# Moving most of the layer-0 feed-forward to the shared seven-product path, with earlier token blocks for layer 1 and right-side weight pools

A Trainium2 kernel in Tile, reviewed for correctness before it was run.

## The reference

~~~python
import math
import jax, jax.numpy as jnp
from jax import lax
import numpy as np
D_MODEL = 1024
BATCH = 1
SEQ = 1024
DEPTH = 2
N_A_LAYERS = DEPTH // 2
N_B_LAYERS = DEPTH - N_A_LAYERS
CONV_WIDTH = 31
N_HEADS = 16
HEAD_DIM = D_MODEL // N_HEADS
D_FF = 4 * D_MODEL
D_PLE = 256
Q_BLOCK = 128
EPS = 1e-6
NEG_BIG = -1e30
kernel_name = "yoco_conformer_fox_hybrid"
def rmsnorm(x, g):
    xf = x.astype(jnp.float32)
    y = xf * lax.rsqrt(jnp.mean(xf * xf, axis=-1, keepdims=True) + EPS)
    return (y * g.astype(jnp.float32)).astype(x.dtype)
def layernorm(x, g, b):
    xf = x.astype(jnp.float32)
    mu = jnp.mean(xf, axis=-1, keepdims=True)
    xc = xf - mu
    var = jnp.mean(xc * xc, axis=-1, keepdims=True)
    y = xc * lax.rsqrt(var + EPS)
    return (y * g.astype(jnp.float32) + b.astype(jnp.float32)).astype(x.dtype)
def conformer_conv(hn, w_pw1, b_pw1, w_dw, b_dw, ln_g, ln_b, w_pw2, b_pw2):
    u = hn @ w_pw1 + b_pw1
    a, g = jnp.split(u, 2, axis=-1)
    u = a * jax.nn.sigmoid(g)
    kern = w_dw[:, None, :].astype(u.dtype)
    u = lax.conv_general_dilated(
        u, kern, window_strides=(1,), padding=((CONV_WIDTH - 1, 0),),
        dimension_numbers=("NWC", "WIO", "NWC"),
        feature_group_count=D_MODEL) + b_dw
    u = layernorm(u, ln_g, ln_b)
    u = jax.nn.silu(u)
    return u @ w_pw2 + b_pw2
def shared_kv(h, kv_norm, w_kvf, b_f):
    B, S, _ = h.shape
    u = rmsnorm(h, kv_norm) @ w_kvf
    k = u[..., :D_MODEL].reshape(B, S, N_HEADS, HEAD_DIM)
    v = u[..., D_MODEL:2 * D_MODEL].reshape(B, S, N_HEADS, HEAD_DIM)
    f_logit = (u[..., 2 * D_MODEL:] + b_f).astype(jnp.float32)
    log_f = jax.nn.log_sigmoid(f_logit)
    c = jnp.cumsum(log_f, axis=1)
    return k, v, jnp.transpose(c, (0, 2, 1))
def fox_attention(hn, w_q, w_o, k, v, c_bhs):
    B, S, _ = hn.shape
    nb = S // Q_BLOCK
    q = (hn @ w_q).reshape(B, S, N_HEADS, HEAD_DIM) * (HEAD_DIM ** -0.5)
    qb = jnp.transpose(q.reshape(B, nb, Q_BLOCK, N_HEADS, HEAD_DIM), (1, 0, 2, 3, 4))
    cb = jnp.transpose(c_bhs.reshape(B, N_HEADS, nb, Q_BLOCK), (2, 0, 1, 3))
    k_pos = jnp.arange(S)
    def one_block(args):
        q_blk, c_blk, i = args
        s = jnp.einsum("bqhd,bkhd->bhqk", q_blk, k,
                       preferred_element_type=jnp.float32)
        bias = c_blk[:, :, :, None] - c_bhs[:, :, None, :]
        q_pos = i * Q_BLOCK + jnp.arange(Q_BLOCK)
        causal = k_pos[None, :] <= q_pos[:, None]
        s = jnp.where(causal, s + bias, NEG_BIG)
        pr = jax.nn.softmax(s, axis=-1)
        return jnp.einsum("bhqk,bkhd->bqhd", pr.astype(v.dtype), v)
    o = lax.map(one_block, (qb, cb, jnp.arange(nb)))
    o = jnp.transpose(o, (1, 0, 2, 3, 4)).reshape(B, S, D_MODEL)
    return o @ w_o
def setup_inputs(seed: int = 0) -> dict:
    key = jax.random.key(seed)
    ks = jax.random.split(key, 32)
    f32 = jnp.float32
    nrm = lambda k, shape, scale: (jax.random.normal(k, shape, f32) * scale)
    gain = lambda k, shape: 1.0 + 0.05 * jax.random.normal(k, shape, f32)
    D = D_MODEL
    x = jax.random.normal(ks[0], (BATCH, SEQ, D), f32)
    p = jax.random.normal(ks[1], (DEPTH, BATCH, SEQ, D_PLE), f32)
    mix_norm = gain(ks[2], (DEPTH, D))
    conv_w_pw1 = nrm(ks[3], (N_A_LAYERS, D, 2 * D), D ** -0.5)
    conv_b_pw1 = nrm(ks[4], (N_A_LAYERS, 2 * D), 0.02)
    conv_w_dw = nrm(ks[5], (N_A_LAYERS, CONV_WIDTH, D), CONV_WIDTH ** -0.5)
    conv_b_dw = nrm(ks[6], (N_A_LAYERS, D), 0.02)
    conv_ln_g = gain(ks[7], (N_A_LAYERS, D))
    conv_ln_b = nrm(ks[8], (N_A_LAYERS, D), 0.02)
    conv_w_pw2 = nrm(ks[9], (N_A_LAYERS, D, D), 0.5 * D ** -0.5)
    conv_b_pw2 = nrm(ks[10], (N_A_LAYERS, D), 0.02)
    kv_norm = gain(ks[11], (D,))
    w_kvf = jnp.concatenate([
        nrm(ks[12], (D, 2 * D), D ** -0.5),
        nrm(ks[13], (D, N_HEADS), 0.1 * D ** -0.5),
    ], axis=1)
    b_f = jax.random.uniform(ks[14], (N_HEADS,), f32, 1.0, 6.0)
    attn_w_q = nrm(ks[15], (N_B_LAYERS, D, D), D ** -0.5)
    attn_w_o = nrm(ks[16], (N_B_LAYERS, D, D), 0.5 * D ** -0.5)
    ffn_norm = gain(ks[17], (DEPTH, D))
    ffn_w1 = nrm(ks[18], (DEPTH, D, D_FF), D ** -0.5)
    ffn_w2 = nrm(ks[19], (DEPTH, D_FF, D), 0.5 * D_FF ** -0.5)
    ple_norm = gain(ks[20], (DEPTH, D))
    ple_w_gate = nrm(ks[21], (DEPTH, D, D), D ** -0.5)
    ple_w_proj = nrm(ks[22], (DEPTH, D_PLE, D), 0.5 * D_PLE ** -0.5)
    final_norm = gain(ks[23], (D,))
    return {"x": x, "p": p, "mix_norm": mix_norm,
            "conv_w_pw1": conv_w_pw1, "conv_b_pw1": conv_b_pw1,
            "conv_w_dw": conv_w_dw, "conv_b_dw": conv_b_dw,
            "conv_ln_g": conv_ln_g, "conv_ln_b": conv_ln_b,
            "conv_w_pw2": conv_w_pw2, "conv_b_pw2": conv_b_pw2,
            "kv_norm": kv_norm, "w_kvf": w_kvf, "b_f": b_f,
            "attn_w_q": attn_w_q, "attn_w_o": attn_w_o,
            "ffn_norm": ffn_norm, "ffn_w1": ffn_w1, "ffn_w2": ffn_w2,
            "ple_norm": ple_norm, "ple_w_gate": ple_w_gate, "ple_w_proj": ple_w_proj,
            "final_norm": final_norm}
def reference(x, p, mix_norm, conv_w_pw1, conv_b_pw1, conv_w_dw, conv_b_dw,
              conv_ln_g, conv_ln_b, conv_w_pw2, conv_b_pw2, kv_norm, w_kvf, b_f,
              attn_w_q, attn_w_o, ffn_norm, ffn_w1, ffn_w2, ple_norm, ple_w_gate,
              ple_w_proj, final_norm):
    h = x
    k = v = c_bhs = None
    for i in range(DEPTH):
        hn = rmsnorm(h, mix_norm[i])
        if i < N_A_LAYERS:
            h = h + conformer_conv(hn, conv_w_pw1[i], conv_b_pw1[i], conv_w_dw[i],
                                   conv_b_dw[i], conv_ln_g[i], conv_ln_b[i],
                                   conv_w_pw2[i], conv_b_pw2[i])
        else:
            j = i - N_A_LAYERS
            if j == 0:
                k, v, c_bhs = shared_kv(h, kv_norm, w_kvf, b_f)
            h = h + fox_attention(hn, attn_w_q[j], attn_w_o[j], k, v, c_bhs)
        hn = rmsnorm(h, ffn_norm[i])
        h = h + jnp.square(jax.nn.relu(hn @ ffn_w1[i])) @ ffn_w2[i]
        gate = jax.nn.sigmoid(rmsnorm(h, ple_norm[i]) @ ple_w_gate[i])
        h = h + gate * (p[i] @ ple_w_proj[i])
    return rmsnorm(h, final_norm)
_drawn_inputs = setup_inputs
def setup_inputs(seed=0):
    import zlib
    import numpy as np
    out = dict(_drawn_inputs(seed))
    spreads = {}
    factors = {'mix_norm': 3.218,
     'conv_b_pw1': 7.937,
     'conv_b_dw': 4.478,
     'conv_ln_g': 3.157,
     'conv_ln_b': 8.0,
     'conv_b_pw2': 2.761,
     'kv_norm': 6.634,
     'ple_norm': 8.0}
    for name, (base, spread) in spreads.items():
        noise = np.random.default_rng([zlib.crc32(name.encode()), seed]).standard_normal(out[name].shape)
        drawn = base * np.exp(spread * noise) if base else spread * noise
        out[name] = __import__('jax').numpy.asarray(drawn.astype(out[name].dtype))
    for name, factor in factors.items():
        out[name] = (out[name] * factor).astype(out[name].dtype)
    return out
~~~

## The kernel before

This version passed the check below.

Parts that the change does not touch are left out, as marked.

~~~python
import itertools
from contextlib import ExitStack
import numpy as np
import concourse.bass as bass
import concourse.tile as tile
from concourse import mybir
from concourse.masks import make_identity
F32 = mybir.dt.float32
F32R = mybir.dt.float32r
BF16 = mybir.dt.bfloat16
AF = mybir.ActivationFunctionType
ALU = mybir.AluOpType
PSUM = bass.MemoryType.PSUM
DRAM = bass.MemoryType.DRAM
P = 128
D = 1024
T = 1024
KT = D // P
HB = 512
NH = T // HB
FF = 4096
NCH = FF // D
NHEAD = 16
HD = 64
CW = 31
PAD = CW - 1
KP = 2
EPS = 1e-6
NEG = -1e30
VEC = {}
# ... lines 31 to 38 left out
NVEC = _off
ONPOOL = (6,)
KSPLIT = 5
LAG = 2
SPLIT0 = 4
URGENT = 4000
class K:
    def __init__(self, ctx, tc, a):
        self.ctx, self.tc, self.nc, self.a = ctx, tc, tc.nc, a
        nc = self.nc
        self.cp = ctx.enter_context(tc.tile_pool(name="cp", bufs=1))
        self.tp = ctx.enter_context(tc.tile_pool(name="tp", bufs=4))
        self.big = ctx.enter_context(tc.tile_pool(name="big", bufs=8))
        self.dr = ctx.enter_context(tc.tile_pool(name="dr", bufs=1, space=DRAM))
        self.vec = self.cp.tile([P, NVEC], F32, name="vec")
        nc.sync.dma_start(self.vec, a["vec"])
        self.ident = self.cp.tile([P, P], F32, name="ident")
        make_identity(nc, self.ident)
        self.ones = self.cp.tile([P, P], F32, name="ones")
        nc.vector.memset(self.ones, 1.0)
        self.meanm = self.cp.tile([P, P], F32, name="meanm")
        nc.vector.memset(self.meanm, 1.0 / D)
        self.mhalf = self.cp.tile([P, 4], F32, name="mhalf")
        nc.vector.memset(self.mhalf, -0.5)
        nc.scalar.activation(self.cp.tile([P, 1], F32, name="tbl"), self.mhalf[:, 0:1], AF.Sigmoid)
    def v(self, name, k=0):
        o, n = VEC[name]
        return self.vec[:, o + k : o + k + 1]
    def pool(self, ctx, name, bufs, space=None):
        kw = {} if space is None else {"space": space}
        return ctx.enter_context(self.tc.tile_pool(name=name, bufs=bufs, reuse_waits="tile", **kw))
    def work_pools(self, ctx, n, raw=2, t=4):
        self.wp, self.raws = self.pool(ctx, f"wp{n}", 3), raw
        self.tt = self.pool(ctx, f"tt{n}", t)
    def slot(self, shape, dt, name):
        return self.big.tile(shape, dt, name=name, tag="big")
    def tmp(self, name, dt=F32, cols=HB):
        return self.tt.tile([P, cols], dt, name=name, tag="t")
    def psum_pools(self, ctx, n, mm=6):
        self.mmp = self.pool(ctx, f"mmp{n}", mm, PSUM)
        self.stp, self.stt = self.pool(ctx, f"stp{n}", 2, PSUM), "st"
    def mm(self, name, cols=HB):
        return self.mmp.tile([P, cols], F32, name=name, tag="mm")
    def split(self, src, h, l, copy=None, sub=None):
        copy = copy or self.nc.scalar.copy
        sub = sub or self.nc.vector
        copy(h, src)
        sub.tensor_tensor(l, src, h.bitcast(F32), ALU.subtract)
    def panel(self, src, kt, name, gain=None, k0=0, width=P, sub=None, pool=None, tag=None):
        nc = self.nc
        if pool is None:
            raw = self.wp.tile([P, kt * width], F32, name=f"raw_{name}", tag="raw", bufs=self.raws)
        else:
            raw = pool.tile([P, kt * width], F32, name=f"raw_{name}", tag=tag)
        nc.sync.dma_start(raw, src)
        if gain is not None:
            r3 = raw.rearrange("p (k m) -> p k m", m=width)
# ... lines 96 to 98 left out
        wh = self.wp.tile([P, kt * width], F32R, name=f"wh_{name}", tag="wh")
        wl = self.wp.tile([P, kt * width], F32R, name=f"wl_{name}", tag="wl")
        self.split(raw, wh, wl, sub=sub)
        r = lambda t: t.rearrange("p (k m) -> p k m", m=width)
        return r(wh), r(wl)
    def mm3(self, ps, w, x, kt, k0=0, start=True, stop=True, more=False):
        wh, wl = w
        xh, xl = x
        for k in range(k0, kt):
            for n, (p, q) in enumerate(((wh, xh), (wh, xl), (wl, xh))):
# ... lines 109 to 112 left out
                )
    def linear(self, src, n, x, evac, name, kt=KT, sub=None, halves=(0, 1)):
        for j in range(n):
            w = self.panel(src[j], kt, f"{name}{j}", sub=sub)
# ... lines 117 to 120 left out
    def bcast(self, col, name):
        nc = self.nc
        with self.tc.high_priority(offset=URGENT):
            bc = self.stp.tile([P, HB], F32, name=f"bc_{name}", tag=self.stt)
# ... lines 125 to 130 left out
    def stile(self, name):
# ... lines 132 to 134 left out
        return self.sqp.tile([P, HB], F32, name=name, tag=self.sqt, bufs=bufs)
    def squares(self, xs, name):
        def sq(k):
            t = self.stile(f"sq_{name}_{k}")
            self.nc.scalar.activation(t, xs(k), AF.Square)
            return t
        return sq
    def rstd(self, xs, name, late=0, ahead=URGENT):
        nc = self.nc
        sq = self.squares(xs, name)
        ps = self.stp.tile([P, HB], F32, name=f"st_{name}", tag=self.stt)
        def reduce(x, first, last):
            with self.tc.high_priority(offset=ahead):
                for b in range(4):
# ... lines 149 to 159 left out
        with self.tc.high_priority(offset=URGENT):
            ms = self.tp.tile([P, 4], F32, name=f"ms_{name}", tag="ms", bufs=4)
            nc.vector.tensor_scalar(ms, ps[:, 0:4], EPS, None, ALU.add)
            r = self.tp.tile([P, 4], F32, name=f"r_{name}", tag="r", bufs=4)
            nc.gpsimd.tensor_tensor(r, ms, self.mhalf, ALU.pow)
        return r, self.bcast(r, name)
    def stats(self, hT, h, name, ahead=URGENT):
        r, ps = self.rstd(lambda k: hT[h][:, k, :], f"{name}{h}", ahead=ahead)
        bc = self.tp.tile([P, HB], F32, name=f"bs_{name}{h}", tag="bc", bufs=2)
        self.nc.scalar.copy(bc, ps)
        return r, bc
    def xpair(self, name, h, pool=None):
        pool = pool or self.big
        return tuple(
            pool.tile([P, KT, HB], F32R, name=f"{name}{q}{h}", tag="big") for q in "hl"
        )
    def operand(self, hT, h, gain, name, pool=None):
        nc = self.nc
        xh, xl = self.xpair(name, h, pool)
# ... lines 179 to 188 left out
        return xh, xl
    def normed(self, hT, gain, name, halves=(0, 1)):
        x = {h: self.operand(hT, h, gain, f"{name}x") for h in halves}
        s = {h: self.stats(hT, h, name) for h in halves}
# ... lines 193 to 203 left out
    def ple_proj(self, l, ahead):
        nc = self.nc
        out = self.dr.tile([KT, P, T], F32, name=f"proj{l}")
        pt = self.slot([P, 2, KP, T], F32R, f"pT{l}")
        for k in range(KP):
            with self.tc.high_priority(offset=ahead()):
                raw = self.wp.tile([P, T], F32, name=f"raw_p{l}{k}", tag="raw", bufs=self.raws)
                nc.sync.dma_start(raw, self.a["pT"][l, :, k * T : (k + 1) * T])
                self.split(raw, pt[:, 0, k, :], pt[:, 1, k, :])
        for j in range(KT):
# ... lines 214 to 217 left out
            for h in range(NH):
                s = slice(h * HB, (h + 1) * HB)
                with self.tc.high_priority(offset=ahead()):
                    ps = self.mm(f"ps_pj{l}{j}{h}")
                    self.mm3(ps, w, (pt[:, 0, :, s], pt[:, 1, :, s]), KP)
                    t = self.tmp(f"pj{l}{j}{h}") if h else self.cv.tile([P, HB], F32, name=f"pj{l}{j}{h}", tag="pj", bufs=2)
                    nc.scalar.copy(t, ps)
                    nc.sync.dma_start(out[j, :, s], t)
        return out
    def glu(self, hT, u, cs, halves, x, s):
        nc, a = self.nc, self.a
        for c in cs:
# ... lines 230 to 257 left out
    def taps(self, u, h, onpool=()):
        nc = self.nc
        y = self.slot([P, KT, HB], F32, f"y{h}")
        for c in range(KT):
# ... lines 262 to 264 left out
            if c in onpool:
                for j in range(CW):
                    m = self.cv.tile([P, HB], F32, name=f"cm{c}{j}{h}", tag="sq", bufs=2) if j else yc
# ... lines 268 to 271 left out
            acc = [self.yp.tile([P, HB], F32, name=f"ya{i}{c}{h}", tag=f"ya{i}") for i in (0, 1)]
# ... lines 273 to 283 left out
    def ln_silu(self, y, h):
# ... lines 285 to 290 left out
        bm = self.stp.tile([P, HB], F32, name=f"cs_m{h}", tag=self.stt)
        with self.tc.high_priority(offset=URGENT):
            nc.tensor.matmul(bm, self.meanm, acc, start=True, stop=True)
        for k in range(KT):
            nc.vector.tensor_tensor(yk(k), yk(k), bm, ALU.subtract)
# ... lines 296 to 303 left out
        for k in range(KT):
            self.split(yk(k), xh[:, k, :], xl[:, k, :], sub=self.subs[h] if k else None)
        return xh, xl
    def pw2(self, hT, x1, h):
        nc = self.nc
        def evac(j, h, ps):
            nc.vector.scalar_tensor_tensor(
                hT[h][:, j, :], ps, self.v("b_pw2", j), hT[h][:, j, :], ALU.add, ALU.add
            )
        self.linear(self.a["wpw2"], KT, {h: x1}, evac, f"pw2{h}", halves=(h,), sub=self.subs[h])
    def ffn(self, hT, l, halves=(0, 1), sub=None):
        nc = self.nc
        a = self.a
        tag = f"{l}{halves[0]}"
        x, s = self.normed(hT, f"ffn{l}", f"f{tag}", halves)
        for c in range(NCH):
            r = {h: self.xpair(f"r{l}{c}", h) for h in halves}
            def evac1(j, h, ps):
                t = self.tmp(f"fa{l}{c}{j}{h}")
                nc.vector.scalar_tensor_tensor(t, ps, 0.0, s[h][1], ALU.max, ALU.mult)
                rh, rl = r[h][0][:, j, :], r[h][1][:, j, :]
                nc.scalar.activation(t, t, AF.Square)
                self.split(t, rh, rl)
            def evac2(j, h, ps):
                nc.vector.tensor_tensor(hT[h][:, j, :], ps, hT[h][:, j, :], ALU.add)
            kw = dict(sub=sub, halves=halves)
            self.linear(a["wf1"][l, c * KT : (c + 1) * KT], KT, x, evac1, f"fa{tag}{c}", **kw)
            self.linear(a["wf2"][l, c], KT, r, evac2, f"fb{tag}{c}", **kw)
    def weight(self, A, t, p, name, pool, sub):
        nc = self.nc
        src = {1: A[0], 2: A[1], 4: A[3], 7: A[2]}.get(p, t)
        if p == 5:
            nc.vector.tensor_tensor(t, A[2], A[3], ALU.add)
        elif p == 6:
            nc.vector.tensor_tensor(t, t, A[0], ALU.subtract)
        elif p == 3:
            nc.vector.tensor_tensor(t, A[1], t, ALU.subtract)
        elif p == 7:
            nc.vector.tensor_tensor(A[2], A[0], A[2], ALU.subtract)
        w = pool.tile([P, 2, 2, HB], F32R, name=f"w{name}", tag="w", bufs=3)
        self.split(src, w[:, 0], w[:, 1], sub=sub)
        r = lambda v: v.rearrange("p (k m) -> p k m", m=P)
        return [(r(w[:, 0, n, :]), r(w[:, 1, n, :])) for n in range(2)]
    def norm4(self, dst, src, gain, k0, bc):
        for k in range(4):
            self.nc.vector.scalar_tensor_tensor(
                dst[:, k], src[:, k0 + k, :], self.v(gain, k0 + k), bc, ALU.mult, ALU.mult
            )
    def parts(self, src, xh, xl, sub=None):
        for q in range(2):
            s = slice(2 * q, 2 * q + 2)
            self.split(src[:, s], xh[:, s], xl[:, s], sub=sub)
        return xh, xl
    def diff(self, d, a, b):
        for q in range(2):
            s = slice(2 * q, 2 * q + 2)
            self.nc.vector.tensor_tensor(d[:, s], a[:, s], b[:, s], ALU.subtract)
    def block(self, name):
        return self.slot([P, 2, 4, HB], F32R, name)
    def tokens_first(self, hT, gain, name):
        hd = self.dr.tile([NH, P, KT * HB], F32, name=f"hd_{name}")
        self.nc.sync.dma_start(hd[0], hT[0].rearrange("p k t -> p (k t)"))
        bc = self.stats(hT, 0, name)[1]
        f = self.slot([P, 2, 4, HB], F32, f"z0{name}")
        x = {}
        for p, i in ((1, 0), (2, 1)):
            self.norm4(f[:, i], hT[0], gain, 4 * i, bc)
            t = self.block(f"x{name}{p}")
            x[p] = self.parts(f[:, i], t[:, 0], t[:, 1])
        return hT, x, f, hd, gain, name
    def tokens_rest(self, hT, x, f, hd, gain, name):
        nc = self.nc
        nc.sync.dma_start(hd[1], hT[1].rearrange("p k t -> p (k t)"))
        xd = self.dr.tile([P, 2, 4, HB], F32, name=f"xd_{name}")
        bc = self.stats(hT, 1, name)[1]
        g = self.slot([P, 2, 4, HB], F32, f"z1{name}")
        def new(p, src):
            t = self.block(f"x{name}{p}")
            x[p] = self.parts(src, t[:, 0], t[:, 1])
        def later():
            nc.sync.dma_start(xd[:, 0], x[2][0].bitcast(F32))
            nc.sync.dma_start(xd[:, 1], x[2][1].bitcast(F32))
            self.norm4(g[:, 1], hT[1], gain, 4, bc)
            self.diff(f[:, 0], g[:, 1], f[:, 0])
            new(6, f[:, 0])
            new(3, g[:, 1])
            self.diff(g[:, 0], g[:, 1], g[:, 0])
            self.diff(f[:, 1], f[:, 1], f[:, 0])
            new(7, g[:, 0])
            new(4, f[:, 1])
            t = self.block(f"x{name}2b")
            nc.sync.dma_start(t.bitcast(F32), xd)
            x[2] = (t[:, 0], t[:, 1])
        self.norm4(g[:, 0], hT[1], gain, 0, bc)
        self.diff(f[:, 0], g[:, 0], f[:, 0])
        new(5, f[:, 0])
        return later
    def seven(self, w, x, n, k4, name, done, order=(1, 2, 5, 6, 3, 7, 4), between=None):
        bank = {}
        for p in order:
            first = p in (1, 5, 2)
            chain = {1: 0, 6: 0, 7: 0, 4: 0, 5: 1, 3: 1, 2: 2}[p]
            xp = x(p)
            for i in range(n):
                if first:
                    bank[chain, i] = self.mm(f"ps{name}_{chain}{p}{i}")
                ps = bank[chain, i]
                self.mm3(ps, w(p, i), xp, k4, start=first, more=not first)
                done(p, i, ps)
            if between:
                between(p)
    def ffn_both(self, l, first):
        nc, a = self.nc, self.a
        rd = self.dr.tile([8, 16, P, HB], F32, name=f"rd{l}")
        with ExitStack() as c:
            self.mmp = self.stp = self.pool(c, f"mmf{l}", 8, PSUM)
            self.stt = "mm"
            self.sqp = None
            sp = self.pool(c, f"sw{l}", 2)
            wr = self.pool(c, f"wr{l}", 4)
            hT, x, _, hd, gain, name = first
            with ExitStack() as c1:
                self.tt = self.pool(c1, f"ev{l}", 16)
                raw = {}
                def load(g):
                    if g % 2:
                        t = self.slot([P, 4, 2, HB], F32, f"rwa{l}{g}")
                        raw[g] = [t[:, b] for b in range(4)]
                    else:
                        raw[g] = [wr.tile([P, 2, HB], F32, name=f"rwa{l}{g}{b}", tag="wr") for b in range(4)]
                    for b in range(4):
                        m, q = b // 2, b % 2
                        nc.sync.dma_start(
                            raw[g][b],
                            a["wf1"][l, 2 * g + 16 * m : 2 * g + 16 * m + 2, :, q * HB : (q + 1) * HB]
                            .rearrange("n p f -> p n f"),
                        )
                load(0)
                load(1)
                rest = []
                def between(p):
                    if p == 1:
                        rest.append(self.tokens_rest(*first))
                    elif p == 2:
                        rest[0]()
                self.ffn_in(l, (0, 1), raw, sp, x, rd, between)
                for g in range(2, 8):
                    load(g)
                    self.ffn_in(l, (g,), raw, sp, x, rd)
            with ExitStack() as c2:
                wq = self.pool(c2, f"wq{l}", 8)
                hT = []
                def load_h():
                    h = len(hT)
                    t = self.slot([P, KT, HB], F32, f"hTc{l}{h}")
                    nc.sync.dma_start(t.rearrange("p k t -> p (k t)"), hd[h])
                    hT.append(t)
                for c in range(4):
                    self.ffn_out(l, c, hT, load_h, wr, wq, sp, rd)
        return hT
    def ffn_in(self, l, gs, raw, sp, x, rd, between=None):
        nc = self.nc
        t = {g: sp.tile([P, 2, HB], F32, name=f"wt{l}{g}", tag="t") for g in gs}
        ws, c = {}, [{} for _ in range(2 * len(gs))]
        def w(p, i):
            g = gs[i // 2]
            if i % 2 == 0:
                sub = nc.vector if p in ((1, 2) if between else (5, 6, 7)) else nc.gpsimd
                ws[p, g] = self.weight(raw[g], t[g], p, f"a{l}{g}{p}", sp, sub)
            return ws[p, g][i % 2]
        def done(p, i, ps):
            d, k = c[i], 2 * gs[0] + i
            tt = lambda q: self.tmp(f"e{l}{k}{q}")
            ve = nc.vector.tensor_tensor
            def keep(q, t):
                nc.sync.dma_start(rd[q, k], t)
            def add(o):
                ve(o, ps, o, ALU.add)
                nc.vector.scalar_tensor_tensor(o, o, 0.0, o, ALU.max, ALU.mult)
                return o
            if p in (1, 5, 6):
                o = d[p] = tt(p)
                nc.scalar.copy(o, ps)
            elif p == 2:
                keep(1, add(d[1]))
            elif p == 3:
                o = add(d[6])
                t1 = d["t1"] = tt(8)
                ve(t1, o, d[1], ALU.subtract)
                keep(5, t1)
            elif p == 7:
                o = add(d[5])
                keep(3, o)
                t2 = d["t2"] = tt(9)
                ve(t2, o, d["t1"], ALU.subtract)
                keep(6, t2)
                ve(d[6], o, d[6], ALU.subtract)
                keep(7, d[6])
            else:
                o = tt(p)
                nc.scalar.activation(o, ps, AF.Relu)
                nc.scalar.activation(o, o, AF.Square)
                keep(2, o)
                t4 = tt(10)
                ve(t4, o, d["t2"], ALU.subtract)
                keep(4, t4)
        self.seven(w, lambda p: x[p], 2 * len(gs), 4, f"a{l}{gs[0]}", done, between=between)
    def ffn_out(self, l, c, hT, load_h, wr, wq, sp, rd):
        nc = self.nc
        raws, ts, ws = [[], []], [], {}
        for b in range(4):
            for q in range(2):
                pool, tag = (wq, "wq") if b > 1 else (wr, "wr")
                raw = pool.tile([P, 2, HB], F32, name=f"rwb{l}{c}{b}{q}", tag=tag)
                nc.sync.dma_start(raw, self.a["wf2s"][l, c, q, :, b].rearrange("p (n f) -> p n f", n=2))
                raws[q].append(raw)
        ts = [sp.tile([P, 2, HB], F32, name=f"wu{l}{c}{q}", tag="t") for q in range(2)]
        def w(p, j):
            q = j // 2
            if j % 2 == 0:
                ws[p, q] = self.weight(raws[q], ts[q], p, f"b{l}{c}{p}{q}", sp, nc.gpsimd)
            return ws[p, q][j % 2]
        def x(p):
            o = self.block(f"rx{l}{c}{p}")
            nc.sync.dma_start(o[:, 1].bitcast(F32), rd[p, 4 * c : 4 * c + 4].rearrange("k p t -> p k t"))
            self.parts(o[:, 1].bitcast(F32), o[:, 0], o[:, 1])
            if len(hT) < NH:
                load_h()
            return o[:, 0], o[:, 1]
        def done(p, j, ps):
            h, k = {1: (0, j), 2: (0, j), 5: (1, j + 4), 6: (1, j), 3: (1, j), 7: (1, j + 4), 4: (0, j + 4)}[p]
            o = hT[h][:, k, :]
            nc.vector.tensor_tensor(o, ps, o, ALU.add)
        order = (1, 5, 6, 3, 7, 2, 4) if c == 3 else (1, 2, 5, 6, 3, 7, 4)
        self.seven(w, x, 4, 4, f"b{l}{c}", done, order)
    def ple(self, hT, l, proj, apart=()):
        nc = self.nc
        x, s = self.normed(hT, f"ple{l}", f"g{l}", apart or (0, 1))
        def evac(j, h, ps):
            pj = self.tmp(f"lpj{l}{j}{h}")
            nc.sync.dma_start(pj, proj[j, :, h * HB : (h + 1) * HB])
            sg = self.tmp(f"gs{l}{j}{h}")
            nc.vector.tensor_tensor(sg, ps, s[h][1], ALU.mult)
            nc.scalar.activation(sg, sg, AF.Sigmoid)
            nc.vector.tensor_tensor(sg, sg, pj, ALU.mult)
            nc.vector.tensor_tensor(hT[h][:, j, :], hT[h][:, j, :], sg, ALU.add)
        for hs in [(h,) for h in apart] or [(0, 1)]:
            self.linear(self.a["wgate"][l], KT, x, evac, f"gt{l}{hs[0]}", halves=hs)
    def final(self, hT, order=(0, 1)):
        nc = self.nc
        out = self.a["out"].rearrange("p (h k t) -> p h k t", h=NH, k=KT)
        for h in order:
            r, bc = self.rstd(lambda k: hT[h][:, k, :], f"fin{h}", late=int(h == order[-1]))
            for k in range(KT):
                nc.vector.scalar_tensor_tensor(
                    hT[h][:, k, :], hT[h][:, k, :], self.v("fin", k), bc, ALU.mult, ALU.mult
                )
                if k % 2:
                    nc.sync.dma_start(out[:, h, k - 1 : k + 1, :], hT[h][:, k - 1 : k + 1, :])
    def first(self, hT):
        nc, tc = self.nc, self.tc
        self.subs = (nc.gpsimd, None)
        with ExitStack() as c1:
            self.work_pools(c1, 0)
            self.psum_pools(c1, 0, 4)
            with ExitStack() as c:
                self.cv = self.pool(c, "cv", 1)
                self.yp = self.pool(c, "yp", 1, PSUM)
                self.sqp = None
                self.wdw = self.cv.tile([P, KT, CW], F32, name="wdw")
                nc.sync.dma_start(self.wdw, self.a["wdw"].rearrange("p (k j) -> p k j", j=CW))
                u = []
                for i in range(KT):
                    t = self.cv.tile([P, PAD + T], F32, name=f"u{i}")
                    nc.vector.memset(t[:, 0:PAD], 0.0)
                    u.append(t)
                x, s = {}, {}
                self.glu(hT, u, range(KT), (0, 1), x, s)
                p0 = tc.cur_priority
                yA = self.taps(u, 0, ONPOOL)
                ahead = lambda: max(tc.cur_priority - p0 + 100, 1)
                pj0, pj1 = self.ple_proj(0, ahead), self.ple_proj(1, ahead)
                self.sqp, self.sqt = self.cv, "sq"
                with tc.high_priority(offset=1):
                    x1 = self.ln_silu(yA, 0)
                p0 = tc.cur_priority
                yB = self.taps(u, 1)
                back = tc.cur_priority - p0
            self.sqp = None
            with tc.high_priority(offset=back + 3000):
                self.pw2(hT, x1, 0)
                self.ffn(hT, 0, (0,), sub=nc.gpsimd)
            self.sqp, self.sqt = self.tp, "bc"
            x1 = self.ln_silu(yB, 1)
            self.pw2(hT, x1, 1)
            self.sqt, self.sqp = "sq", self.pool(c1, "sq0", 3)
            self.ffn(hT, 0, (1,))
            self.ple(hT, 0, pj0)
        return pj1
    def attention(self, hT):
        nc, tc, a = self.nc, self.tc, self.a
        hd = self.dr.tile([NH, P, KT * HB], F32, name="hd")
        for h in range(NH):
            nc.sync.dma_start(hd[h], hT[h].rearrange("p k t -> p (k t)"))
        cd = self.dr.tile([NHEAD, T], F32, name="cd")
        od = self.dr.tile([KT, P, T], F32, name="od")
        with ExitStack() as c2:
            self.work_pools(c2, 1, 1, 3)
            self.at = self.pool(c2, "at", 2)
            self.mmp = self.pool(c2, "mmp2", 2, PSUM)
            self.sp = self.pool(c2, "sp", 3, PSUM)
            self.trp = self.pool(c2, "trp", 2, PSUM)
            self.pop = self.pool(c2, "pop", 1, PSUM)
            self.stp, self.stt = self.trp, "t"
            self.sqp, self.sqt = self.at, "pt"
            mask = self.cp.tile([P, P], F32, name="mask")
            nc.gpsimd.memset(mask, 0.0)
            nc.gpsimd.affine_select(
                out=mask, in_=mask, compare_op=ALU.is_ge, fill=NEG, base=0,
                pattern=[[-1, P]], channel_multiplier=1,
            )
            self.mask = mask
            self.qls = [self.at.tile([P, 2, T], F32R, name=f"ql{i}", tag=f"ql{i}", bufs=1) for i in range(2)]
# ... lines 627 to 629 left out
            self.tri = self.cp.tile([P, P], F32, name="tri")
# ... lines 631 to 634 left out
            self.bfr = self.cp.tile([P, NHEAD], F32, name="bfr")
            nc.sync.dma_start(self.bfr, a["bf"].partition_broadcast(P))
            self.zf = self.cp.tile([P, KT, NHEAD], F32, name="zf")
            self.x, self.s = self.normed(hT, None, "at")
            NP = NHEAD // 2
# ... lines 640 to 650 left out
            for i, (p, e, u) in enumerate(units):
                if i % 8 == 0:
# ... lines 653 to 655 left out
                    fills = []
                    if p % 2 == 0 and p + 2 < NP:
                        fills.append(self.project_v(p // 2 + 1, cur))
                    if p + 1 < NP:
                        fills.append(self.project_qk(p + 1, cur))
                    if p == NP - 2:
                        self.load_h(hd, 0)
                    if p == NP - 1:
                        self.load_h(hd, 1)
                    fills = [itertools.chain(*fills)]
                    cur[p, "cb"] = self.gate_rows(p, cd)
                late.append((self.scores(cur, p, e, u), cur, p, e, u))
                if len(late) > 1:
                    self.values(*late.pop(0), o, od)
                next(fills[0], None)
                if i >= 8 * (NP - 2) + 3 and tail < KSPLIT:
                    self.load_o(od, tail)
                    tail += 1
            while late:
                self.values(*late.pop(0), o, od)
            self.flush(0)
            for k0, k1, h in ((0, KSPLIT, 0), (KSPLIT, NP, 0), (0, KSPLIT, 1)):
                for _ in self.out_product(k0, k1, (h,), self.at):
                    pass
                if k0 == 0 and h == 0:
                    for p in range(KSPLIT, NP - 1):
                        self.load_o(od, p)
        with ExitStack() as c3:
            self.work_pools(c3, 2)
            self.psum_pools(c3, 2)
            self.sqp = None
            first = self.tokens_first(self.hn, "ffn1", "f1")
            for _ in self.out_product(KSPLIT, NP, (1,)):
                pass
        return first
    def load_h(self, hd, h):
        t = self.slot([P, KT, HB], F32, f"hTb{h}")
        self.nc.sync.dma_start(t.rearrange("p k t -> p (k t)"), hd[h])
        self.hn.append(t)
    def load_o(self, od, p):
        if self.xo is None:
            self.xo = [self.xpair("xo", h) for h in range(NH)]
        raw = self.wp.tile([P, T], F32, name=f"raw_o{p}", tag="raw", bufs=self.raws)
        self.nc.sync.dma_start(raw, od[p])
        for h in range(NH):
            x = self.xo[h]
            self.split(raw[:, h * HB : (h + 1) * HB], x[0][:, p, :], x[1][:, p, :])
    def out_product(self, k0, k1, halves=(0, 1), pool=None):
        hn, xo = self.hn, self.xo
        for j in range(KT):
            w = self.panel(self.a["wo"][j][:, k0 * P : k1 * P], k1 - k0, f"wo{k0}{j}{halves[0]}", pool=pool, tag="cb")
            for h in halves:
                ps = self.mm(f"ps_wo{k0}{j}{h}")
                self.mm3(ps, w, [x[:, k0:k1, :] for x in xo[h]], k1 - k0)
                self.nc.vector.tensor_tensor(hn[h][:, j, :], ps, hn[h][:, j, :], ALU.add)
            yield
    def gates(self, cd):
        nc = self.nc
        g = self.at.tile([P, T - P], F32, name="gate0", tag="pr0")
        gr = self.at.tile([P, T], F32, name="gate1", tag="pr1")
# ... lines 716 to 728 left out
        N = NHEAD
# ... lines 730 to 733 left out
        st = self.stp.tile([P, HB], F32, name="st_c", tag=self.stt)
        nc.tensor.matmul(st[:, 0:P], self.tri, z, start=True, stop=False)
        nc.tensor.matmul(st[:, N:P], self.ones, x[:, N:P], start=False, stop=True)
        ctok = self.cp.tile([P, KT, N], F32, name="ctok")
        nc.vector.tensor_copy(ctok.rearrange("p b n -> p (b n)"), st[:, 0:P])
        rows = gr[0:N, :]
        for h in range(NH):
            st = self.stp.tile([P, HB], F32, name=f"st_r{h}", tag=self.stt)
# ... lines 742 to 746 left out
    def gate_rows(self, p, cd):
        out = []
        for e in range(2):
            n = 2 * p + e
            cb = self.at.tile([P, T], F32, name=f"cb{n}", tag="cb")
# ... lines 752 to 754 left out
    def project_v(self, g, dst):
# ... lines 756 to 761 left out
        V = self.slot([P, KT, 4, P], F32R, f"V{g}")
        dst[f"V{g}"] = V
        for j in range(KT):
# ... lines 765 to 783 left out
            if j % 2:
                yield
    def project_qk(self, p, dst):
        nc, a, x, s = self.nc, self.a, self.x, self.s
        lo, hi = slice(0, HD), slice(HD, P)
# ... lines 789 to 816 left out
    def scores(self, cur, p, e, u):
# ... lines 818 to 821 left out
        pr = [self.at.tile([P, T - (1 - b) * P], F32, name=f"pr{n}{u}{b}", tag=f"pr{b}") for b in range(2)]
        for b in range(2):
            i = 2 * u + b
            W = (i + 1) * P
# ... lines 826 to 829 left out
            sm = self.tp.tile([P, 8], F32, name=f"sm{n}{i}", tag="sm", bufs=6)
            m = 0
            for lo in range(0, W, HB):
                hi = min(lo + HB, W)
                cols = max(hi - lo, 256)
                ps = self.sp.tile([P, HB], F32, name=f"s{n}{i}{lo}", tag="s")
# ... lines 836 to 851 left out
    def values(self, pr, cur, p, e, u, o, od):
        nc = self.nc
        n = 2 * p + e
        V = cur[f"V{p // 2}"]
        r, r2 = slice(e * HD, (e + 1) * HD), slice((1 - e) * HD, (2 - e) * HD)
        po = None
        def product(jp, pt):
            nonlocal po
            if jp == 0:
                po = self.pop.tile([P, 256], F32, name=f"po{n}{u}", tag="po")
# ... lines 862 to 883 left out
        for jp in range(u + 1):
            ps = self.trp.tile([P, HB], F32, name=f"t{n}{u}{jp}", tag="t")
            pt = self.at.tile([P, 2, HB], F32R, name=f"pt{n}{u}{jp}", tag="pt", bufs=3)
            f = P if jp == u else 0
            for jj in range(2):
                for b in range(2):
                    if jp == u and jj > b:
                        continue
                    c = (1 - jj) * 256 + b * P
                    j = 2 * jp + jj
                    nc.tensor.transpose(ps[:, c : c + P], pr[b][:, j * P : (j + 1) * P], self.ident)
            if f:
                nc.gpsimd.memset(pt[:, :, 0:P].bitcast(F32), 0.0)
            self.split(ps[:, f:HB], pt[:, 0, f:HB], pt[:, 1, f:HB])
            self.steps.append((product, jp, pt))
            self.flush(LAG)
    def flush(self, lag):
        while len(self.steps) > lag:
            f, jp, pt = self.steps.pop(0)
            f(jp, pt)
def build(tc, a):
    with ExitStack() as ctx:
        k = K(ctx, tc, a)
        with ExitStack() as c:
            k.psum_pools(c, 9)
            hT = k.load_x()
        pj1 = k.first(hT)
        hT = k.ffn_both(1, k.attention(hT))
        with ExitStack() as c:
            k.work_pools(c, 3)
            k.psum_pools(c, 3)
            k.sqt, k.sqp = "sq", k.pool(c, "sq3", 3)
            k.ple(hT, 1, pj1, apart=(1, 0))
            k.final(hT, (1, 0))
def _panels(w, width=P):
    kk, m = w.shape
    return np.ascontiguousarray(
        w.reshape(kk // P, P, m // width, width).transpose(2, 1, 0, 3)
    ).reshape(m // width, P, kk // P * width)
def _halves(x):
    return np.ascontiguousarray(
        x.T.reshape(KT, P, NH, HB).transpose(1, 2, 0, 3)
    ).reshape(P, NH * KT * HB)
def prep(inputs):
    i = {n: np.asarray(v) for n, v in inputs.items()}
    col = lambda v: v.reshape(-1, P).T
    wkvf = i["w_kvf"]
    vec = np.concatenate(
        [col(i["mix_norm"][0]), col(i["mix_norm"][1]), col(i["conv_b_pw1"][0]), col(i["conv_b_dw"][0]),
         col(i["conv_ln_g"][0]), col(i["conv_ln_b"][0]), col(i["conv_b_pw2"][0]), col(i["kv_norm"]),
         col(i["ffn_norm"][0]), col(i["ffn_norm"][1]), col(i["ple_norm"][0]), col(i["ple_norm"][1]),
         col(i["final_norm"])], axis=1)
    return {
        "xT": _halves(i["x"][0]),
        "vec": np.ascontiguousarray(vec),
        "wdw": np.ascontiguousarray(i["conv_w_dw"][0].T.reshape(KT, P, CW).transpose(1, 0, 2)).reshape(P, KT * CW),
        "pT": np.stack([
            np.ascontiguousarray(i["p"][l, 0].T.reshape(KP, P, T).transpose(1, 0, 2)).reshape(P, KP * T)
            for l in range(2)]),
        "wproj": np.stack([_panels(i["ple_w_proj"][l], 4 * P) for l in range(2)]),
        "wgate": np.stack([_panels(i["ple_w_gate"][l]) for l in range(2)]),
        "wpw1": _panels(i["conv_w_pw1"][0]),
        "wpw2": _panels(i["conv_w_pw2"][0]),
        "wf1": np.stack([_panels(i["ffn_w1"][l]) for l in range(2)]),
        "wf2": np.stack([
            np.stack([_panels(i["ffn_w2"][l, c * D : (c + 1) * D]) for c in range(NCH)]) for l in range(2)]),
        "wf2s": np.stack([
            np.ascontiguousarray(
                i["ffn_w2"][l].reshape(2, 4, 4, P, 2, 2, 2, P).transpose(1, 5, 3, 4, 0, 6, 2, 7)
            ).reshape(4, 2, P, 4, D) for l in range(2)]),
        "wq": _panels(i["attn_w_q"][0]),
        "wk": _panels(np.ascontiguousarray(wkvf[:, :D])),
        "wv0": _panels(np.concatenate([wkvf[:, D : D + 4 * HD], wkvf[:, 2 * D :]], axis=1), 4 * HD + NHEAD)[0],
        "wv": _panels(np.ascontiguousarray(wkvf[:, D + 4 * HD : 2 * D]), 4 * HD),
        "bf": i["b_f"].reshape(1, NHEAD),
        "wo": _panels(i["attn_w_o"][0]),
    }
def unpack(o):
    return np.ascontiguousarray(
        o.reshape(P, NH, KT, HB).transpose(1, 3, 2, 0)
    ).reshape(1, T, D)
def kernel(**inputs):
    import concourse.bacc as _bacc
    from concourse.bass_utils import run_bass_kernel_spmd as _run
    nc = _bacc.Bacc(
        "TRN2", target_bir_lowering=False, num_devices=1, dynamic_dma_scratch_size=1024
    )
    arrays = prep(inputs)
    aps = {
        n: nc.dram_tensor(f"in_{n}", v.shape, mybir.dt.from_np(v.dtype), kind="ExternalInput").ap()
        for n, v in arrays.items()
    }
    aps["out"] = nc.dram_tensor("out", (P, NH * KT * HB), F32, kind="ExternalOutput").ap()
    with tile.TileContext(nc, schedule_with_timeline_sim=True) as tc:
        build(tc, aps)
    r = _run(nc, [{f"in_{n}": v for n, v in arrays.items()}], core_ids=[0])
    return unpack(r.results[0]["out"])
~~~

## The change

Layer 0 used the plain split-float product for all four feed-forward chunks. Now only chunk 0 is computed that way, and for half 0 it overlaps the convolution. The other 3072 hidden columns go through the seven-product block scheme that layer 1 already used, which saves tensor-engine work. `ffn_both` takes the panel offset, block count, packed second weight and residual source as arguments. The layer-1 token blocks for half 0 are prepared inside the attention scope, and the feed-forward weight pools sit on the right side of SBUF so that their loads can start earlier.

~~~diff
--- before.py
+++ after.py
@@ -63,10 +63,12 @@
         nc.scalar.activation(self.cp.tile([P, 1], F32, name="tbl"), self.mhalf[:, 0:1], AF.Sigmoid)
     def v(self, name, k=0):
         o, n = VEC[name]
         return self.vec[:, o + k : o + k + 1]
-    def pool(self, ctx, name, bufs, space=None):
+    def pool(self, ctx, name, bufs, space=None, side=None):
         kw = {} if space is None else {"space": space}
+        if side is not None:
+            kw["side"] = side
         return ctx.enter_context(self.tc.tile_pool(name=name, bufs=bufs, reuse_waits="tile", **kw))
     def work_pools(self, ctx, n, raw=2, t=4):
         self.wp, self.raws = self.pool(ctx, f"wp{n}", 3), raw
         self.tt = self.pool(ctx, f"tt{n}", t)
@@ -310,14 +312,14 @@
             nc.vector.scalar_tensor_tensor(
                 hT[h][:, j, :], ps, self.v("b_pw2", j), hT[h][:, j, :], ALU.add, ALU.add
             )
         self.linear(self.a["wpw2"], KT, {h: x1}, evac, f"pw2{h}", halves=(h,), sub=self.subs[h])
-    def ffn(self, hT, l, halves=(0, 1), sub=None):
+    def ffn(self, hT, l, halves, chunks, sub=None):
         nc = self.nc
         a = self.a
         tag = f"{l}{halves[0]}"
         x, s = self.normed(hT, f"ffn{l}", f"f{tag}", halves)
-        for c in range(NCH):
+        for c in chunks:
             r = {h: self.xpair(f"r{l}{c}", h) for h in halves}
             def evac1(j, h, ps):
                 t = self.tmp(f"fa{l}{c}{j}{h}")
                 nc.vector.scalar_tensor_tensor(t, ps, 0.0, s[h][1], ALU.max, ALU.mult)
@@ -327,9 +329,10 @@
             def evac2(j, h, ps):
                 nc.vector.tensor_tensor(hT[h][:, j, :], ps, hT[h][:, j, :], ALU.add)
             kw = dict(sub=sub, halves=halves)
             self.linear(a["wf1"][l, c * KT : (c + 1) * KT], KT, x, evac1, f"fa{tag}{c}", **kw)
-            self.linear(a["wf2"][l, c], KT, r, evac2, f"fb{tag}{c}", **kw)
+            self.linear(a["wf2"][c], KT, r, evac2, f"fb{tag}{c}", **kw)
+        return s
     def weight(self, A, t, p, name, pool, sub):
         nc = self.nc
         src = {1: A[0], 2: A[1], 4: A[3], 7: A[2]}.get(p, t)
         if p == 5:
@@ -359,32 +362,38 @@
             s = slice(2 * q, 2 * q + 2)
             self.nc.vector.tensor_tensor(d[:, s], a[:, s], b[:, s], ALU.subtract)
     def block(self, name):
         return self.slot([P, 2, 4, HB], F32R, name)
-    def tokens_first(self, hT, gain, name):
-        hd = self.dr.tile([NH, P, KT * HB], F32, name=f"hd_{name}")
-        self.nc.sync.dma_start(hd[0], hT[0].rearrange("p k t -> p (k t)"))
-        bc = self.stats(hT, 0, name)[1]
-        f = self.slot([P, 2, 4, HB], F32, f"z0{name}")
+    def keep(self, dst, hT):
+        self.nc.sync.dma_start(dst, hT.rearrange("p k t -> p (k t)"))
+    def tokens_first(self, src, bc, gain, name):
+        f = self.slot([P, KT, HB], F32, f"z0{name}")
+        src = self.fetch(f, src)
+        f = f.rearrange("p (i k) t -> p i k t", i=2)
         x = {}
         for p, i in ((1, 0), (2, 1)):
-            self.norm4(f[:, i], hT[0], gain, 4 * i, bc)
+            self.norm4(f[:, i], src, gain, 4 * i, bc)
             t = self.block(f"x{name}{p}")
             x[p] = self.parts(f[:, i], t[:, 0], t[:, 1])
-        return hT, x, f, hd, gain, name
-    def tokens_rest(self, hT, x, f, hd, gain, name):
-        nc = self.nc
-        nc.sync.dma_start(hd[1], hT[1].rearrange("p k t -> p (k t)"))
+        return x, f, gain, name
+    def fetch(self, f, src):
+        if len(src.shape) == 3:
+            return src
+        self.nc.sync.dma_start(f.rearrange("p k t -> p (k t)"), src)
+        return f
+    def tokens_rest(self, x, f, gain, name, src, bc):
+        nc = self.nc
         xd = self.dr.tile([P, 2, 4, HB], F32, name=f"xd_{name}")
-        bc = self.stats(hT, 1, name)[1]
-        g = self.slot([P, 2, 4, HB], F32, f"z1{name}")
-        def new(p, src):
+        g = self.slot([P, KT, HB], F32, f"z1{name}")
+        src = self.fetch(g, src)
+        g = g.rearrange("p (i k) t -> p i k t", i=2)
+        def new(p, s):
             t = self.block(f"x{name}{p}")
-            x[p] = self.parts(src, t[:, 0], t[:, 1])
+            x[p] = self.parts(s, t[:, 0], t[:, 1])
         def later():
             nc.sync.dma_start(xd[:, 0], x[2][0].bitcast(F32))
             nc.sync.dma_start(xd[:, 1], x[2][1].bitcast(F32))
-            self.norm4(g[:, 1], hT[1], gain, 4, bc)
+            self.norm4(g[:, 1], src, gain, 4, bc)
             self.diff(f[:, 0], g[:, 1], f[:, 0])
             new(6, f[:, 0])
             new(3, g[:, 1])
             self.diff(g[:, 0], g[:, 1], g[:, 0])
@@ -393,9 +402,9 @@
             new(4, f[:, 1])
             t = self.block(f"x{name}2b")
             nc.sync.dma_start(t.bitcast(F32), xd)
             x[2] = (t[:, 0], t[:, 1])
-        self.norm4(g[:, 0], hT[1], gain, 0, bc)
+        self.norm4(g[:, 0], src, gain, 0, bc)
         self.diff(f[:, 0], g[:, 0], f[:, 0])
         new(5, f[:, 0])
         return later
     def seven(self, w, x, n, k4, name, done, order=(1, 2, 5, 6, 3, 7, 4), between=None):
@@ -411,18 +420,17 @@
                 self.mm3(ps, w(p, i), xp, k4, start=first, more=not first)
                 done(p, i, ps)
             if between:
                 between(p)
-    def ffn_both(self, l, first):
+    def ffn_both(self, l, x, hd, t0, n, w2, rest, pair):
         nc, a = self.nc, self.a
-        rd = self.dr.tile([8, 16, P, HB], F32, name=f"rd{l}")
+        rd = self.dr.tile([8, n, P, HB], F32, name=f"rd{l}")
         with ExitStack() as c:
             self.mmp = self.stp = self.pool(c, f"mmf{l}", 8, PSUM)
             self.stt = "mm"
             self.sqp = None
-            sp = self.pool(c, f"sw{l}", 2)
-            wr = self.pool(c, f"wr{l}", 4)
-            hT, x, _, hd, gain, name = first
+            sp = self.pool(c, f"sw{l}", 2, side="right")
+            wr = self.pool(c, f"wr{l}", 4, side="right")
             with ExitStack() as c1:
                 self.tt = self.pool(c1, f"ev{l}", 16)
                 raw = {}
                 def load(g):
@@ -432,35 +440,34 @@
                     else:
                         raw[g] = [wr.tile([P, 2, HB], F32, name=f"rwa{l}{g}{b}", tag="wr") for b in range(4)]
                     for b in range(4):
                         m, q = b // 2, b % 2
+                        r = t0 + 2 * g + n * m
                         nc.sync.dma_start(
-                            raw[g][b],
-                            a["wf1"][l, 2 * g + 16 * m : 2 * g + 16 * m + 2, :, q * HB : (q + 1) * HB]
-                            .rearrange("n p f -> p n f"),
+                            raw[g][b], a["wf1"][l, r : r + 2, :, q * HB : (q + 1) * HB].rearrange("n p f -> p n f")
                         )
-                load(0)
-                load(1)
-                rest = []
+                late = []
                 def between(p):
                     if p == 1:
-                        rest.append(self.tokens_rest(*first))
+                        late.append(rest())
                     elif p == 2:
-                        rest[0]()
-                self.ffn_in(l, (0, 1), raw, sp, x, rd, between)
-                for g in range(2, 8):
-                    load(g)
-                    self.ffn_in(l, (g,), raw, sp, x, rd)
+                        late[0]()
+                gs = [(0, 1)] if pair else [(0,)]
+                gs += [(g,) for g in range(len(gs[0]), n // 2)]
+                for i, g in enumerate(gs):
+                    for j in g:
+                        load(j)
+                    self.ffn_in(l, g, raw, sp, x, rd, None if i else between)
             with ExitStack() as c2:
                 wq = self.pool(c2, f"wq{l}", 8)
                 hT = []
                 def load_h():
                     h = len(hT)
                     t = self.slot([P, KT, HB], F32, f"hTc{l}{h}")
                     nc.sync.dma_start(t.rearrange("p k t -> p (k t)"), hd[h])
                     hT.append(t)
-                for c in range(4):
-                    self.ffn_out(l, c, hT, load_h, wr, wq, sp, rd)
+                for c in range(n // 4):
+                    self.ffn_out(l, c, hT, load_h, wr, wq, sp, rd, w2, c == n // 4 - 1)
         return hT
     def ffn_in(self, l, gs, raw, sp, x, rd, between=None):
         nc = self.nc
         t = {g: sp.tile([P, 2, HB], F32, name=f"wt{l}{g}", tag="t") for g in gs}
@@ -507,16 +514,16 @@
                 t4 = tt(10)
                 ve(t4, o, d["t2"], ALU.subtract)
                 keep(4, t4)
         self.seven(w, lambda p: x[p], 2 * len(gs), 4, f"a{l}{gs[0]}", done, between=between)
-    def ffn_out(self, l, c, hT, load_h, wr, wq, sp, rd):
+    def ffn_out(self, l, c, hT, load_h, wr, wq, sp, rd, w2, last):
         nc = self.nc
         raws, ts, ws = [[], []], [], {}
         for b in range(4):
             for q in range(2):
                 pool, tag = (wq, "wq") if b > 1 else (wr, "wr")
                 raw = pool.tile([P, 2, HB], F32, name=f"rwb{l}{c}{b}{q}", tag=tag)
-                nc.sync.dma_start(raw, self.a["wf2s"][l, c, q, :, b].rearrange("p (n f) -> p n f", n=2))
+                nc.sync.dma_start(raw, w2[c, q, :, b].rearrange("p (n f) -> p n f", n=2))
                 raws[q].append(raw)
         ts = [sp.tile([P, 2, HB], F32, name=f"wu{l}{c}{q}", tag="t") for q in range(2)]
         def w(p, j):
             q = j // 2
@@ -533,9 +540,9 @@
         def done(p, j, ps):
             h, k = {1: (0, j), 2: (0, j), 5: (1, j + 4), 6: (1, j), 3: (1, j), 7: (1, j + 4), 4: (0, j + 4)}[p]
             o = hT[h][:, k, :]
             nc.vector.tensor_tensor(o, ps, o, ALU.add)
-        order = (1, 5, 6, 3, 7, 2, 4) if c == 3 else (1, 2, 5, 6, 3, 7, 4)
+        order = (1, 5, 6, 3, 7, 2, 4) if last else (1, 2, 5, 6, 3, 7, 4)
         self.seven(w, x, 4, 4, f"b{l}{c}", done, order)
     def ple(self, hT, l, proj, apart=()):
         nc = self.nc
         x, s = self.normed(hT, f"ple{l}", f"g{l}", apart or (0, 1))
@@ -589,18 +596,33 @@
                 p0 = tc.cur_priority
                 yB = self.taps(u, 1)
                 back = tc.cur_priority - p0
             self.sqp = None
+            hp = self.dr.tile([NH, P, KT * HB], F32, name="hp")
+            hq = self.dr.tile([NH, P, KT * HB], F32, name="hq")
             with tc.high_priority(offset=back + 3000):
                 self.pw2(hT, x1, 0)
-                self.ffn(hT, 0, (0,), sub=nc.gpsimd)
-            self.sqp, self.sqt = self.tp, "bc"
+                self.keep(hp[0], hT[0])
+                s0 = self.ffn(hT, 0, (0,), (0,), sub=nc.gpsimd)[0]
+                self.keep(hq[0], hT[0])
+        with ExitStack() as c1:
+            self.work_pools(c1, 4, 1, 3)
+            self.psum_pools(c1, 4)
+            self.sqt, self.sqp = "sq", self.pool(c1, "sq0", 3)
             x1 = self.ln_silu(yB, 1)
             self.pw2(hT, x1, 1)
-            self.sqt, self.sqp = "sq", self.pool(c1, "sq0", 3)
-            self.ffn(hT, 0, (1,))
-            self.ple(hT, 0, pj0)
-        return pj1
+            self.keep(hp[1], hT[1])
+            first = self.tokens_first(hp[0], s0[1], "ffn0", "f0")
+            s1 = self.ffn(hT, 0, (1,), (0,))[1]
+            self.keep(hq[1], hT[1])
+            late = self.tokens_rest(*first, hp[1], s1[1])
+        hT = self.ffn_both(0, first[0], hq, 8, 12, self.a["wf2s0"], lambda: late, False)
+        with ExitStack() as c1:
+            self.work_pools(c1, 5)
+            self.psum_pools(c1, 5)
+            self.sqt, self.sqp = "sq", self.pool(c1, "sq5", 3)
+            self.ple(hT, 0, pj0, (1, 0))
+        return hT, pj1
     def attention(self, hT):
         nc, tc, a = self.nc, self.tc, self.a
         hd = self.dr.tile([NH, P, KT * HB], F32, name="hd")
         for h in range(NH):
@@ -673,22 +695,26 @@
                     tail += 1
             while late:
                 self.values(*late.pop(0), o, od)
             self.flush(0)
+            hf = self.dr.tile([NH, P, KT * HB], F32, name="hf")
             for k0, k1, h in ((0, KSPLIT, 0), (KSPLIT, NP, 0), (0, KSPLIT, 1)):
                 for _ in self.out_product(k0, k1, (h,), self.at):
                     pass
-                if k0 == 0 and h == 0:
+                if h == 0 and k0 == 0:
                     for p in range(KSPLIT, NP - 1):
                         self.load_o(od, p)
+                elif h == 0:
+                    with tc.high_priority(offset=1):
+                        self.keep(hf[0], self.hn[0])
+                        first = self.tokens_first(self.hn[0], self.stats(self.hn, 0, "f1")[1], "ffn1", "f1")
         with ExitStack() as c3:
-            self.work_pools(c3, 2)
+            self.work_pools(c3, 2, 1, 1)
             self.psum_pools(c3, 2)
             self.sqp = None
-            first = self.tokens_first(self.hn, "ffn1", "f1")
             for _ in self.out_product(KSPLIT, NP, (1,)):
                 pass
-        return first
+        return self.hn, hf, first
     def load_h(self, hd, h):
         t = self.slot([P, KT, HB], F32, f"hTb{h}")
         self.nc.sync.dma_start(t.rearrange("p k t -> p (k t)"), hd[h])
         self.hn.append(t)
@@ -906,10 +932,14 @@
         k = K(ctx, tc, a)
         with ExitStack() as c:
             k.psum_pools(c, 9)
             hT = k.load_x()
-        pj1 = k.first(hT)
-        hT = k.ffn_both(1, k.attention(hT))
+        hT, pj1 = k.first(hT)
+        hT, hf, first = k.attention(hT)
+        def rest():
+            k.keep(hf[1], hT[1])
+            return k.tokens_rest(*first, hT[1], k.stats(hT, 1, "f1")[1])
+        hT = k.ffn_both(1, first[0], hf, 0, 16, a["wf2s1"], rest, True)
         with ExitStack() as c:
             k.work_pools(c, 3)
             k.psum_pools(c, 3)
             k.sqt, k.sqp = "sq", k.pool(c, "sq3", 3)
@@ -919,8 +949,13 @@
     kk, m = w.shape
     return np.ascontiguousarray(
         w.reshape(kk // P, P, m // width, width).transpose(2, 1, 0, 3)
     ).reshape(m // width, P, kk // P * width)
+def _blocks(w):
+    c = w.shape[0] // D
+    return np.ascontiguousarray(
+        w.reshape(2, c, 4, P, 2, 2, 2, P).transpose(1, 5, 3, 4, 0, 6, 2, 7)
+    ).reshape(c, 2, P, 4, D)
 def _halves(x):
     return np.ascontiguousarray(
         x.T.reshape(KT, P, NH, HB).transpose(1, 2, 0, 3)
     ).reshape(P, NH * KT * HB)
@@ -944,14 +979,11 @@
         "wgate": np.stack([_panels(i["ple_w_gate"][l]) for l in range(2)]),
         "wpw1": _panels(i["conv_w_pw1"][0]),
         "wpw2": _panels(i["conv_w_pw2"][0]),
         "wf1": np.stack([_panels(i["ffn_w1"][l]) for l in range(2)]),
-        "wf2": np.stack([
-            np.stack([_panels(i["ffn_w2"][l, c * D : (c + 1) * D]) for c in range(NCH)]) for l in range(2)]),
-        "wf2s": np.stack([
-            np.ascontiguousarray(
-                i["ffn_w2"][l].reshape(2, 4, 4, P, 2, 2, 2, P).transpose(1, 5, 3, 4, 0, 6, 2, 7)
-            ).reshape(4, 2, P, 4, D) for l in range(2)]),
+        "wf2": _panels(i["ffn_w2"][0, :D])[None],
+        "wf2s0": _blocks(i["ffn_w2"][0, D:]),
+        "wf2s1": _blocks(i["ffn_w2"][1]),
         "wq": _panels(i["attn_w_q"][0]),
         "wk": _panels(np.ascontiguousarray(wkvf[:, :D])),
         "wv0": _panels(np.concatenate([wkvf[:, D : D + 4 * HD], wkvf[:, 2 * D :]], axis=1), 4 * HD + NHEAD)[0],
         "wv": _panels(np.ascontiguousarray(wkvf[:, D + 4 * HD : 2 * D]), 4 * HD),
~~~

## The check

The check is the build for the chip, then a run in the instruction-level simulator with its race detector on. The run must end, and the outputs must be finite and agree with the reference within bounds. The ways it can end:

A. it passes
B. a data race: two accesses to the same memory (SBUF, PSUM or DRAM) that nothing orders, a PSUM bank conflict among them
C. a semaphore race: a wait that different increments can meet, or an increment or clear that is not ordered with a wait and can change what the wait sees
D. deadlock or hang: instructions wait on each other for ever, whether the build finds the cycle, the simulator stops, or the run times out
E. NaN or inf turns up in an output or on the way
F. wrong values: finite, but they differ from the reference by more than the check allows
G. a read of memory that was never written or still holds another tile's data, or an access out of bounds
H. the build refuses the kernel: no space, an operand or instruction that the hardware rules do not allow, or a check of the builder such as low-precision accumulation
I. the chip stops the program with an error

## The review, before the run

**Least trusted place: the eight `big` slots across `first` and `ffn_both(0, ...)`.** Tiles of this tag are first written in code order.
- After chunk 0 of half 0, the order is the `ln_silu` pair, `z0f0`, `x1`, `x2`, the half-1 operand pair, the `r` pair, `z1f0`, `x5`.
- The peak is hT[1], z0, x1, x2, the operand pair and the `r` pair, which is exactly 8. By then `yB` has been split and the `ln_silu` pair consumed by `pw2`, because the half-1 operand needs `pw2`'s result.
- `z1f0` takes a slot from the operand pair once the first products end.
- In `later()`, z0, x1, x2, z1, x5, x6, x3 and x7 make 8. `x4` takes z1 after x7 is split, or x2 after product 2 and the `xd` stores. The reload takes another freed slot.
- Steady state is seven blocks plus one odd-group `rwa` tile, again 8. With `pair=False`, `load(1)` comes after these. No cycle is found.

**Attention tail.** `tokens_first` now follows `out_product(KSPLIT, NP, (0,))`, the last reader of the half-0 `xo` pair. Live tiles are two `hn`, two `xo`, z0, x1 and x2, so 7. `stats` there uses `trp` (2 banks: sum and broadcast) and the `pt` tag, as the earlier `normed` did.

**`bc` tag, 2 buffers.** `s0[1]` is last read in `tokens_first`, before the half-1 statistics are allocated. `s1[1]` is last read in `later()`, before `ple` allocates its own. The old use of `bc` for squares is gone from this area.

**Residual and normalisation.** `self.keep(hp[0], hT[0])` stores the state before `ffn`, and `hq` stores it after chunk 0. Blocks are built from `hp` with the statistics of that same state; `load_h` reads `hq`. Tile orders `evac2` behind the `hp` store, and the DRAM tiles are tracked. `hf[1]` is stored in `rest()` after the final half-1 `out_product`.

**In-place fetch.** `fetch` fills z0 or z1, then `norm4` writes `f[:, i][:, k]` from `src[:, 4*i+k]`, the same element. In `tokens_rest`, `g[:, 1]` stays raw until `later()` normalises it. `hp[0]` has rank 2 and `hn[0]` rank 3, so the shape test picks correctly.

**Indices.** `r = t0 + 2 * g + n * m` with t0=8, n=12, g≤5 ends at panel 32. `rd` has 12 blocks, and k runs 0 to 11. `ffn_out` runs 3 chunks reading `4*c:4*c+4`. `_blocks` on 3072 rows gives c=3 with the old transpose, and the row halves 1536 apart match `n*m`. `wf2` keeps rows 0:1024 as one chunk, indexed `[c]` with c=0. The last-chunk order still loads both halves first, since c=0 is not last.

**Closures.** `rest` in `build` reads `hT` before `ffn_both` rebinds it. For layer 0, `lambda: late` returns the deferred function. `x(p)` is fetched before `between(2)` replaces `x[2]`.

**PSUM.** The new scope uses 6+2=8 banks; `mmf0` uses 8. A single group holds at most four accumulators at once, and both are opened after earlier pools close.

**SBUF.** The right-side pools take 32+16 KiB and the left `ev`/`wq` 32 KiB, the same total as before. They can overlap addresses of earlier left pools, so ordering depends on Tile's release tracking. `tt2` and `stp2` in the last attention scope now hold no tile, which should be harmless. `tt4` has 3 buffers where `ln_silu` had 4; the visible use needs few at once, but part of that function is not shown.

**Numerics.** The extra block subtractions cost some low bits in layer 0. Operands are normalised and keep the high/low split, and layer 1 already passes with the same scheme.

Chances: A 80%, B 3%, C 1%, D 5%, E 1%, F 4%, G 2%, H 4%, I 0%.
Forecast: A.

## The result

The version passed the check. It also gave the right result on a Trainium2 chip.

## Why

No earlier failing try or run with a part left out is shown. The pass in the simulator and the right result on the chip settle that the version holds. The reasons below come from the printed code.

**Two residual states.** Chunk 0 of layer 0 is added into `hT` by `evac2`, but the blocks for the other 3072 hidden columns must come from the state before the feed-forward. `self.keep(hp[0], hT[0])` stands before `ffn`, and `self.keep(hq[0], hT[0])` stands after it. `tokens_first(hp[0], s0[1], "ffn0", "f0")` pairs the old state with the statistics of that state. `ffn_both(0, first[0], hq, ...)` resumes accumulation from the new one. Tile tracks the reads of `hT` by the stores and the later writes by `evac2`. Swapping `hp` and `hq` would have given finite wrong values (not run).

**Panel arithmetic.** Chunk 0 uses `wf1` panels 0 to 7. The rest use `r = t0 + 2 * g + n * m` with t0=8, n=12, g up to 5 and m up to 1, so the last slice is 30:32. `_blocks` splits 3072 rows as 2 × 3 × 4 × 128, so its two halves lie 1536 rows apart, which is 12 panels and equals `n * m`. Each half then holds 12 row blocks, indexed `4 * c : 4 * c + 4` for c from 0 to 2. This is the same order in which `rd` is filled. Had the old 16 stayed in the offset, the slice would have run past 32 panels (not run).

**The eight `big` slots.** During chunk 0 of half 1 the live tiles are `hT[1]`, z0, x1, x2, the operand pair and the `r` pair, which is eight. z1 and x5 come later in code and take the slots of the operand pair, whose last reader is the `wf1` product. In `later()` the eight are z0, z1, x1, x2, x5, x6, x3 and x7. x4 takes the slot of z1 after x7 is split, or that of x2 after product 2 and the `xd` stores. Afterwards seven blocks and one odd-group raw tile fill the tag. `pair=False` keeps `load(1)` behind `later()` in code; with the pair, one more slot would be held during the peak.

**The `bc` tag of two buffers.** `s0[1]` must now live across `ln_silu(yB, 1)`, because `tokens_first` reads it afterwards. The old line that drew the squares of that call from `bc` is replaced by the `sq0` pool. With the old line kept, the squares would have competed with `s0[1]` for two slots (not run).

**In-place normalisation.** For layer 0, `fetch` fills z0 or z1, and `norm4` reads `src[:, k0 + k, :]` and writes the same columns. `g[:, 1]` stays raw until `later()`, whose `src` is the unsplit view of the same tile.

**DRAM round trips.** `hp`, `hq` and `hf` are written by one DMA and read by another. The page "DMA: Bandwidth & Descriptors" of the Trainium skill says that sharing a queue does not order such a pair and that a semaphore wait is needed. Tile generates those waits, and the race detector reported nothing.

**Space and banks.** The right-side pools take 48 KiB per partition and `ev` or `wq` takes 32 KiB, as before. The PSUM pools open together take at most eight banks.

The evidence does not settle how the right-side pools were placed against the earlier left ones, how wide the numeric margin was, or whether the kernel became faster.

## On a chip

Two engines that touch one PSUM bank and quadrant at once are a case that the PSUM page of the Trainium skill says the chip neither arbitrates nor stalls. The check counts a PSUM bank conflict that nothing orders as a race, and none was reported. The chip run also gave the right result, which agrees with that as far as that run reaches.

## The review in hindsight

The forecast was right. The deciding step was the slot count for `big` over `first` and `ffn_both(0, ...)`: it reached eight and named the tiles whose slots `z1f0` and `x4` can take. The check of which residual state feeds the blocks and which feeds `load_h` closed the main route to wrong values.

One gap stands in the PSUM paragraph. "A single group holds at most four accumulators at once" covers only `ffn_in` with one group. `ffn_out` calls `seven` with four panels, so chain 0 holds four banks while chain 1 or chain 2 holds four more. That is exactly eight, as it also is for the paired first call of layer 1. Eight fit, and the scheme is unchanged from the version that passed, but the line as written does not show it. In `rest()` for layer 1 the statistics need two banks beside the four of product 1, which also fits and was not counted.

The removal of the old `bc` squares was noted, but not that those squares would otherwise share the two buffers with `s0[1]`, which is now held across `ln_silu(yB, 1)`.

## What to carry to other kernels

When part of an accumulation moves to another path, write down which state each path normalises and which state it adds to, and check that the statistics belong to the first. When a fixed size becomes a parameter, recompute every offset, pack order and last-trip test from the new number. When a tile's last read moves later, recount its tag at the new peak in order of first write, including short-lived tiles that borrow the same tag.
